# A change to a kernel

A Trainium2 kernel in Tile. Each change is traced through the code before it is run; then its result is given, and at the end why.

## The inputs

From the reference program:

~~~python
D_MODEL = 1024
BATCH = 1
SEQ = 1024
DEPTH = 2
D_MIX = D_MODEL
W_CONV = D_MIX // 4
W_GLA = D_MIX // 4
W_MLA = D_MIX // 4
W_CFM = D_MIX // 4
SC_WIDTH = 3
GLA_HEADS = 4
GLA_DV = W_GLA // GLA_HEADS
GLA_DK = GLA_DV // 2
GLA_LOWRANK = 16
GLA_TAU = 16.0
GLA_CHUNK = 64
MLA_HEADS = 4
MLA_V_DIM = W_MLA // MLA_HEADS
MLA_NOPE = 64
MLA_ROPE = 32
MLA_Q_RANK = 256
MLA_KV_RANK = 128
ROPE_BASE = 10000.0
Q_BLOCK = 128
CFM_WIDTH = 31
D_FF = 2816
FFN_CONV_WIDTH = 3
DN_ALPHA = (2.0 * DEPTH) ** 0.25
DN_BETA = (8.0 * DEPTH) ** -0.25
EPS = 1e-5
SPLIT_SIZES = (
    W_CONV, W_CONV, W_CONV,
    GLA_HEADS * GLA_DK, GLA_HEADS * GLA_DK, W_GLA, W_GLA,
    GLA_LOWRANK, GLA_LOWRANK,
    MLA_Q_RANK, MLA_KV_RANK, MLA_ROPE,
    2 * W_CFM,
)
D_IN = sum(SPLIT_SIZES)
kernel_name = 'hybrid_parallel_groups_deepnorm_encoder'
_drawn_inputs = setup_inputs
def setup_inputs(seed: int = 0) -> dict:
    key = jax.random.key(seed)
    ks = jax.random.split(key, 32)
    L = DEPTH
    nrm = lambda k, shape, scale: jax.random.normal(k, shape, jnp.float32) * scale
    gain = lambda k, shape: 1.0 + 0.02 * jax.random.normal(k, shape, jnp.float32)
    offsets = jax.random.randint(ks[1], (BATCH, 1), 0, SEQ, dtype=jnp.int32)
    positions = jnp.arange(SEQ, dtype=jnp.int32)[None, :] + offsets
    return {
        'x': jax.random.normal(ks[0], (BATCH, SEQ, D_MODEL), jnp.float32),
        'positions': positions,
        'ln_in_g': gain(ks[2], (D_MODEL,)),
        'ln_in_b': nrm(ks[3], (D_MODEL,), 0.02),
        'w_in': nrm(ks[4], (L, D_MODEL, D_IN), D_MODEL ** -0.5),
        'w_sc_conv': nrm(ks[5], (L, SC_WIDTH, W_CONV), SC_WIDTH ** -0.5),
        'w_gla_a_up': nrm(ks[6], (L, 2, GLA_LOWRANK, GLA_HEADS * GLA_DK), GLA_LOWRANK ** -0.5),
        'b_gla_a': nrm(ks[7], (L, 2, GLA_HEADS * GLA_DK), 0.02),
        'g_gla_head': gain(ks[8], (L, W_GLA)),
        'g_mla_q': gain(ks[9], (L, MLA_Q_RANK)),
        'w_mla_uq': nrm(ks[10], (L, MLA_Q_RANK, MLA_HEADS * (MLA_NOPE + MLA_ROPE)), MLA_Q_RANK ** -0.5),
        'g_mla_kv': gain(ks[11], (L, MLA_KV_RANK)),
        'w_mla_ukv': nrm(ks[12], (L, MLA_KV_RANK, MLA_HEADS * (MLA_NOPE + MLA_V_DIM)), MLA_KV_RANK ** -0.5),
        'w_cfm_dw': nrm(ks[13], (L, CFM_WIDTH, W_CFM), CFM_WIDTH ** -0.5),
        'g_cfm_ln': gain(ks[14], (L, W_CFM)),
        'b_cfm_ln': nrm(ks[15], (L, W_CFM), 0.02),
        'g_branch': gain(ks[16], (L, D_MIX)),
        'w_out': nrm(ks[17], (L, D_MIX, D_MODEL), DN_BETA * D_MIX ** -0.5),
        'ln1_g': gain(ks[18], (L, D_MODEL)),
        'ln1_b': nrm(ks[19], (L, D_MODEL), 0.02),
        'w_ffn_up': nrm(ks[20], (L, D_MODEL, 2 * D_FF), D_MODEL ** -0.5),
        'w_ffn_dw': nrm(ks[21], (L, FFN_CONV_WIDTH, 2 * D_FF), FFN_CONV_WIDTH ** -0.5),
        'w_ffn_down': nrm(ks[22], (L, D_FF, D_MODEL), DN_BETA * D_FF ** -0.5),
        'ln2_g': gain(ks[23], (L, D_MODEL)),
        'ln2_b': nrm(ks[24], (L, D_MODEL), 0.02),
    }
def setup_inputs(seed=0):
    import zlib
    import numpy as np
    out = dict(_drawn_inputs(seed))
    spreads = {}
    factors = {'b_gla_a': 8.0,
     'g_gla_head': 8.0,
     'g_mla_q': 8.0,
     'g_mla_kv': 6.668,
     'g_cfm_ln': 8.0,
     'b_cfm_ln': 8.0,
     'g_branch': 5.643}
    for name, (base, spread) in spreads.items():
        noise = np.random.default_rng([zlib.crc32(name.encode()), seed]).standard_normal(out[name].shape)
        drawn = base * np.exp(spread * noise) if base else spread * noise
        out[name] = __import__('jax').numpy.asarray(drawn.astype(out[name].dtype))
    for name, factor in factors.items():
        out[name] = (out[name] * factor).astype(out[name].dtype)
    return out
~~~

## The kernel

This version passes the check below. Parts that the changes do not touch are left out, as marked.

~~~python
import math
from contextlib import ExitStack
import concourse.bass as bass
import concourse.tile as tile
from concourse import mybir
from concourse.masks import make_identity
from concourse._compat import with_exitstack
F32 = mybir.dt.float32
F32R = mybir.dt.float32r
U8 = mybir.dt.uint8
I32 = mybir.dt.int32
AF = mybir.ActivationFunctionType
# ... lines 13 to 16 left out
P = 128
S = 1024
D = 1024
DEPTH = 2
NT = S // P
NK = D // P
HALF = 512
D_FF = 2816
NFF = D_FF // P
ALPHA = (2.0 * DEPTH) ** 0.25
# ... lines 27 to 29 left out
DV = 64
CH = 32
NC = S // CH
# ... lines 33 to 35 left out
TMW = 2 * 16 + RQ + RKV + ROPE
CFM_W = 31
C_SCB, C_SCC, C_SCH, C_Q, C_K, C_V, C_G, C_TM, C_A, C_GATE = 0, 256, 512, 768, 896, 1024, 1280, 1536, 1984, 2240
# ... lines 39 to 42 left out
def two_pi_parts(n=6, bits=8):
# ... lines 44 to 47 left out
    for _ in range(n):
        m, e = math.frexp(rest)
        c = math.ldexp(math.floor(m * 2 ** bits), e - bits)
        parts.append(c)
        rest -= c
    return parts
def rr(ap, dims, off=0):
    return bass.AP(tensor=ap.tensor, offset=ap.offset + off, ap=[list(ap.ap[0])] + [list(d) for d in dims])
class Net:
    def __init__(self, ctx, tc):
        self.tc = tc
        self.nc = nc = tc.nc
        ec = ctx.enter_context
# ... lines 61 to 68 stand in the diff
        self.n = 0
        self.ident = self.cpool.tile([P, P], F32, name="ident")
        make_identity(nc, self.ident)
        self.mhalf = self.cpool.tile([P, NC], F32, name="mhalf")
        nc.vector.memset(self.mhalf, -0.5)
        self.tiny = self.cpool.tile([P, 1], F32, name="tiny")
        nc.vector.memset(self.tiny, 2.0 ** -63)
    def nm(self, s):
        self.n += 1
        return f"{s}_{self.n}"
    def a(self, name, dtype=F32, shape=(P, 2, S)):
        return self.act.tile(list(shape), dtype, tag="a", name=self.nm(name))
    def p2(self, name):
        return self.ps.tile([P, S], F32, tag="p2", bufs=2, name=self.nm(name))
    def hb(self, name):
        return self.ps.tile([P, HALF], F32, tag="hb", bufs=4, name=self.nm(name))
    def sm(self, shape, name, tag=None, bufs=None, dtype=F32):
        kw = {} if bufs is None else {"bufs": bufs}
# ... lines 87 to 96 stand in the diff
            eng.tensor_tensor(lo[:, c], src[:, c], hi[:, c], op=ALU.subtract)
    def split_g(self, src, hi, lo, g):
        nc = self.nc
        nc.scalar.activation(hi, src, AF.Copy, scale=g)
        nc.vector.scalar_tensor_tensor(out=lo, in0=src, scalar=g, in1=hi, op0=ALU.mult, op1=ALU.subtract)
    def raw(self):
        return self.wraw.tile([P, S], F32, tag="raw", name=self.nm("raw"))
    def wtile(self):
        return self.wpool.tile([P, S], F32R, tag="w", name=self.nm("w"))
    def load_rows(self, rows, eng=None, dst=None):
        nc = self.nc
        r = self.raw()
        n = P // len(rows)
        for i, ap in enumerate(rows):
            nc.sync.dma_start(r[i * n:(i + 1) * n, :], ap)
        hi, lo = dst or (self.wtile(), self.wtile())
        self.split(r, hi, lo, eng)
        return hi, lo
    def load_cols(self, w, c0, eng=None):
        nc = self.nc
        r = self.raw()
        nc.sync.dma_start(r.rearrange("p (k m) -> p k m", k=NK),
                          w[:, c0:c0 + P].rearrange("(k p) m -> p k m", p=P))
        hi, lo = self.wtile(), self.wtile()
        self.split(r, hi, lo, eng)
        return hi, lo
    def load_perm(self, w, c0):
        nc = self.nc
        raws = []
        for i in range(2):
            r = self.raw()
            nc.sync.dma_start(r.rearrange("p (k m) -> p k m", k=NK),
                              w[:, c0 + i * P:c0 + (i + 1) * P].rearrange("(k p) m -> p k m", p=P))
            raws.append(r.rearrange("p (k h two v) -> p k h two v", k=NK, h=2, two=2))
        out = []
        for pl in range(2):
            hi, lo = self.wtile(), self.wtile()
            hv, lv = (x.rearrange("p (k i h v) -> p k i h v", k=NK, i=2, h=2) for x in (hi, lo))
            for i in range(2):
# ... lines 136 to 145 stand in the diff
        t = self.sm([P, n], f"rsq{n}")
        nc.gpsimd.tensor_scalar(t, var, eps, None, op0=ALU.add)
        nc.gpsimd.tensor_tensor(out, t, self.mhalf[:, :n], op=ALU.pow)
    def rows_T(self, loads, n, name):
        nc = self.nc
        st = self.raw()
        r = 0
        for ap in loads:
            if len(ap.shape) == 3:
                nc.sync.dma_start(st[r:r + ap.shape[0], :P].rearrange("r (h v) -> r h v", h=ap.shape[1]), ap)
            else:
                nc.sync.dma_start(st[r:r + ap.shape[0], :P], ap)
            r += ap.shape[0]
        assert r == n <= P
        ps = self.hb("rowps")
        nc.tensor.transpose(ps[:, :n], st[:n, :P], self.ident[:n, :n])
        out = self.cpool.tile([P, n], F32, tag=name, name=self.nm(name))
        nc.vector.tensor_copy(out, ps[:, :n])
        return out
    def norm(self, x, g, b, eps, last=False):
        nc = self.nc
        st = self.sm([P, 2, 6], "st")
        for j in range(2):
            nc.vector.bn_stats(st[:, j, :], x[:, j * HALF:(j + 1) * HALF])
        mv = self.sm([P, 2], "mv")
        nc.vector.bn_aggr(mv, st)
        rs = self.sm([P, 2], "rs")
        nc.vector.tensor_scalar(rs[:, 1:2], mv[:, 0:1], -1.0, None, op0=ALU.mult)
        self.rsqrt(rs[:, 0:1], mv[:, 1:2], eps)
        nc.gpsimd.tensor_tensor(rs[:, 1:2], rs[:, 1:2], rs[:, 0:1], op=ALU.mult)
        c = slice(0, HALF)
        nc.vector.scalar_tensor_tensor(out=x[:, c], in0=x[:, c], scalar=mv[:, 0:1], in1=g[:, c],
                                       op0=ALU.subtract, op1=ALU.mult)
        nc.vector.scalar_tensor_tensor(out=x[:, c], in0=x[:, c], scalar=rs[:, 0:1], in1=b[:, c],
                                       op0=ALU.mult, op1=ALU.add)
        c = slice(HALF, S)
        nc.scalar.activation(x[:, c], x[:, c], AF.Identity, bias=rs[:, 1:2], scale=rs[:, 0:1])
        nc.vector.tensor_tensor(x[:, c], x[:, c], g[:, c], op=ALU.mult)
        (nc.vector if last else nc.gpsimd).tensor_tensor(x[:, c], x[:, c], b[:, c], op=ALU.add)
    def new_hT(self):
        return [[self.hTp.tile([P, NK, HALF], F32R, tag="hT", name=self.nm("hT")) for _ in range(2)]
                for _ in range(2)]
    def to_hT(self, x, t, hT):
        nc = self.nc
        c = (t % 4) * P
        for q in range(2):
            ps = self.hb("tps")
            for k in range(4):
                kk = 4 * q + k
                nc.tensor.transpose(ps[:, k * P:(k + 1) * P], x[:, kk * P:(kk + 1) * P], self.ident)
            hi, lo = (h[:, 4 * q:4 * q + 4, c:c + P] for h in hT[t // 4])
            self.split(ps.rearrange("p (k t) -> p k t", k=4), hi, lo)
    def dense(self, ps, w, hT, halves=(0, 1)):
        nc = self.nc
        whi, wlo = (x.rearrange("p (k m) -> p k m", k=NK) for x in w)
        for f in halves:
            xhi, xlo = hT[f]
            o = ps[:, f * HALF:(f + 1) * HALF]
            for k in range(NK):
                nc.tensor.matmul(o, whi[:, k, :], xhi[:, k, :], start=k == 0, stop=False)
                nc.tensor.matmul(o, whi[:, k, :], xlo[:, k, :], start=False, stop=False)
                nc.tensor.matmul(o, wlo[:, k, :], xhi[:, k, :], start=False, stop=k == NK - 1)
    def dense_g(self, ps, w, hT):
        nc = self.nc
        whi, wlo = (x.rearrange("p (k m) -> p k m", k=NK) for x in w)
        for f in range(2):
            xhi, xlo = hT[f]
            o = ps[:, f * HALF:(f + 1) * HALF]
# ... lines 214 to 224 stand in the diff
        nc.vector.scalar_tensor_tensor(out=out[:, 1:], in0=src[:, :S - 1], scalar=w[0], in1=out[:, 1:],
# ... lines 226 to 281 stand in the diff
        self.C2 = cp.tile([P, NT, ROPE], F32, name="ropeC")
        self.S2 = cp.tile([P, NT, ROPE], F32, name="ropeS")
        hr = ROPE // 2
        ti = self.a("tabi", I32, (P, S))
        tf = self.a("tabf", F32, (P, 2 * S))
        pi_ = ti[:, :NT]
        nc.sync.dma_start(pi_, positions.rearrange("o (t p) -> p (o t)", p=P))
        pf = tf[:, :NT]
        nc.vector.tensor_copy(pf, pi_)
        fr = tf[:, NT:NT + hr]
        for j in range(hr):
            nc.gpsimd.memset(fr[:, j:j + 1], INV_FREQ[j])
        x, k = (tf[:, 128 * i:128 * (i + 1)].rearrange("p (t r) -> p t r", t=NT) for i in (1, 2))
        nc.vector.tensor_tensor(x, pf.unsqueeze(2).broadcast_to([P, NT, hr]),
                                fr.unsqueeze(1).broadcast_to([P, NT, hr]), op=ALU.mult)
        magic = 1.5 * 2.0 ** 23
        nc.vector.tensor_scalar(k, x, 1.0 / (2 * math.pi), magic, op0=ALU.mult, op1=ALU.add)
        nc.vector.tensor_scalar(k, k, -magic, None, op0=ALU.add)
        for c in two_pi_parts():
            nc.vector.scalar_tensor_tensor(out=x, in0=k, scalar=-c, in1=x, op0=ALU.mult, op1=ALU.add)
# ... lines 302 to 304 left out
        nc.vector.tensor_scalar(self.S2[:, :, :hr], self.S2[:, :, hr:], -1.0, None, op0=ALU.mult)
        nc.vector.scalar_tensor_tensor(out=k, in0=x, scalar=-1.0, in1=x, op0=ALU.mult, op1=ALU.max)
        nc.vector.tensor_scalar(k, k, -1.0, math.pi / 2, op0=ALU.mult, op1=ALU.add)
        nc.scalar.activation(self.C2[:, :, :hr], k, AF.Sin)
        nc.vector.tensor_copy(self.C2[:, :, hr:], self.C2[:, :, :hr])
    def masks(self):
        nc = self.nc
        self.msk = []
        ti = self.a("mski", I32, (P, S))
        tf = self.a("mskf", F32, (P, S))
# ... lines 315 to 319 left out
        for m in (1, 2, 4, 8, 16):
            k = self.cpool.tile([P, CH], U8, name=f"mask{m}")
            lo, hi = tf[:, :CH], tf[:, CH:2 * CH]
            nc.vector.tensor_scalar(lo, row, m, None, op0=ALU.is_ge)
            nc.vector.tensor_scalar(hi, row, 2 * m, None, op0=ALU.is_lt)
            nc.vector.tensor_tensor(k, lo, hi, op=ALU.mult)
            self.msk.append(k)
# ... lines 327 to 347 left out
    def tm_weights(self, w_in, between):
        nc = self.nc
        out = []
        for c in range(4):
# ... lines 352 to 354 left out
            hl = self.a("tmw", F32R, (P, 2, 2, TMW))
# ... lines 356 to 360 left out
    def tm_tile(self, t, hT, tw, dbuf, gk):
# ... lines 362 to 364 left out
        xhi, xlo = hT[t // 4]
# ... lines 366 to 386 left out
    def finalize(self, y, g, dst, wide=False):
# ... lines 388 to 409 left out
        for q in range(S // w):
            fs = slice(q * w, (q + 1) * w)
# ... lines 412 to 423 left out
    def gates(self, A, gaT, was, biases):
        nc = self.nc
        E, Z = self.a("gE"), self.a("gZ")
        for d in range(2):
            for f in range(2):
                fs = slice(f * HALF, (f + 1) * HALF)
# ... lines 430 to 446 left out
    def gla(self, dense, gaT, wup, rows, holder, fill):
# ... lines 448 to 451 left out
        nc.scalar.activation(qs, dense(C_Q), AF.Copy, scale=DK ** -0.5)
# ... lines 453 to 455 left out
        A = self.a("glaA")
# ... lines 457 to 468 left out
        def blocks(lhs, rhs, half):
# ... lines 470 to 506 left out
        V = holder['V']
        St = [self.a("St", F32, (P, NC, DV)) for _ in range(2)]
        def dstate(d, quarter):
# ... lines 510 to 518 left out
            for i in (range(8) if d == 0 else range(7, -1, -1)):
                c = quarter * 8 + i
                src = ps[:, i * DV:(i + 1) * DV]
                if (d == 0 and c == 0) or (d == 1 and c == NC - 1):
                    nc.vector.tensor_copy(St[d][:, c], src)
                else:
                    T = (TAf, TAb)[d]
# ... lines 526 to 533 left out
        for qt in range(4):
            ps = self.hb("ops")
            for i in range(8):
                c = qt * 8 + i
                cs = slice(c * CH, (c + 1) * CH)
                ops = [(Sm, lambda q: rr(V[q, 0, cs], [[S, 2], [1, CH]]))]
# ... lines 540 to 584 left out
    def cfm_finish(self, acc, rows):
# ... lines 586 to 588 left out
        rs = self.sm([P, NT], "crs", bufs=2)
        nb = self.sm([P, NT], "cnb", bufs=2)
        for q in range(2):
# ... lines 592 to 606 left out
            for t in range(4):
                tt = q * 4 + t
                nc.scalar.activation(xn[:, tt], ps[:, t * 256:(t + 1) * 256], AF.Identity, bias=nb[:, tt:tt + 1],
                                     scale=rs[:, tt:tt + 1])
# ... lines 611 to 623 left out
    def mla_cT(self, dbuf, gk, rows):
# ... lines 625 to 632 left out
        src = gk[:, :, 1]
# ... lines 634 to 639 left out
        for k in (2, 0, 1):
            hl = self.a("cT", F32R)
            for q in range(2):
                fs = slice(q * HALF, (q + 1) * HALF)
# ... lines 644 to 650 left out
    def mla_prep(self, w, side):
# ... lines 652 to 657 left out
        hi, lo = self.wtile(), self.wtile()
# ... lines 659 to 661 left out
        for k in range(2):
            r = self.raw()
            nc.sync.dma_start(r[:, :nw], w['w_mla_uq'][k * P:(k + 1) * P, :])
            hi, lo = self.wtile(), self.wtile()
            self.split(r[:, :nw], hi[:, :nw], lo[:, :nw])
            wq.append((hi[:, :nw], lo[:, :nw]))
        kc = self.hTp.tile([P, NT, NH, QD], F32, tag="hT", name=self.nm("kc"))
        vt = self.hTp.tile([P, NT, NH, 2 * VD], F32R, tag="hT", name=self.nm("vt"))
        qc = self.hTp.tile([P, NT, NH, QD], F32, tag="hT", name=self.nm("qc"))
# ... lines 671 to 701 left out
    def mla_head(self, qc, kc, h, out):
        out += [self.a("qk", F32R) for _ in range(2)]
        for q in range(2):
            fs = slice(q * HALF, (q + 1) * HALF)
# ... lines 706 to 714 left out
    def mla_attn(self, qc, kc, vt, qk0, y):
# ... lines 716 to 719 left out
        def scores(h, t):
# ... lines 721 to 728 left out
            for f in range(2):
                fs = slice(f * HALF, (f + 1) * HALF)
# ... lines 731 to 743 left out
                    pt = self.hTp.tile([P, 2, NK, 2 * P], F32R, tag="hT", name=self.nm("pT"))
# ... lines 745 to 779 left out
    def mixer_in(self, hT, w, rows, gk, spill, dbuf):
        nc = self.nc
        w_in = w['w_in']
# ... lines 783 to 789 left out
        taps = [None]
# ... lines 791 to 800 left out
        def work():
# ... lines 802 to 809 left out
            acc = hold['acc'] = self.a("cfacc")
            taps[0] = self.cfm_conv(u, acc, rows['cfm'])
            V = self.a("V")
# ... lines 813 to 848 left out
        while step(W, 16):
            step(M)
        while step(M):
            pass
        while step(taps[0]):
            pass
        return self.finalize(ya, rows['ga'], spill[0:256]), hold['acc']
    def _dense1(self, w_in, c0, hT):
        wt = self.pre.pop(c0, None) or self.load_cols(w_in, c0, self.nc.gpsimd)
        ps = self.p2("dn")
        self.dense(ps, wt, hT)
        return ps
    def w_out_rows(self, w_out, kt, dst=None):
        if kt // 2 == 1:
            rows = [w_out[256 + hh * 64 + (kt % 2) * 32:256 + hh * 64 + (kt % 2) * 32 + 32, :] for hh in range(4)]
        else:
            rows = [w_out[kt * P:(kt + 1) * P, :]]
        return self.load_rows(rows, None if dst else self.nc.gpsimd, dst)
    def w_out_ahead(self, w_out, spill):
        nc = self.nc
        ws, ys = {}, {}
        self.wo = ws, ys
        for kt in range(4):
            ws[kt] = self.w_out_rows(w_out, kt)
            yield 0
        for kt in range(4):
            if kt % 2 == 0:
                hl = self.hTp.tile([P, 2, 2, S], F32R, tag="hT", name=self.nm("yhl"))
            src = self.raw()
            nc.sync.dma_start(src, spill[kt * P:(kt + 1) * P, :])
            ys[kt] = hl[:, kt % 2]
            self.split(src, ys[kt][:, 0], ys[kt][:, 1])
            yield 1
    def w_out(self, yc, acc, w_out, rows, h, hsp, before_last):
        nc = self.nc
        ws, ys = self.wo
        def tile(t, kts):
            c = slice(t * P, (t + 1) * P)
            for f in range(2):
                fs = slice(f * HALF, (f + 1) * HALF)
                ps = self.hb("wop")
                for i, kt in enumerate(kts):
                    y = ys[kt]
                    self.mm3(ps, (y[:, 0, c], y[:, 1, c]), (ws[kt][0][:, fs], ws[kt][1][:, fs]), i == 0,
                             i == len(kts) - 1)
                nc.vector.scalar_tensor_tensor(out=h[t][:, fs], in0=ps, scalar=1.0 / ALPHA, in1=h[t][:, fs],
                                               op0=ALU.mult, op1=ALU.add)
                next(R, None)
# ... lines 897 to 903 stand in the diff
            halves((4, 5), yc)
            yield
            for kt in (6, 7):
                wt = self.a("wo", F32R)
                ws[kt] = self.w_out_rows(w_out, kt, (wt[:, 0], wt[:, 1]))
            yd = yield from self.cfm_finish(acc, rows)
            yield from self.finalize((yd[:, 0], yd[:, 1]), rows['gd'], None, True)
            halves((6, 7), yd)
        R = rest()
        for kts in ((0, 1), (2, 3)):
            for t in range(NT):
                if kts[0] == 0 and t % 2 == 0:
                    hp = self.a("h")
                    for i in range(2):
                        h.append(hp[:, i])
                        nc.sync.dma_start(hp[:, i], hsp[(t + i) * P:(t + i + 1) * P, :])
                tile(t, kts)
            if kts[0] == 0:
                for kt in (4, 5):
# ... lines 923 to 929 stand in the diff
    def run(self, x, positions, ln_in, layers, out):
        nc = self.nc
        LAG = 2
        nxt = {}
        def start(l):
            if l == DEPTH:
                return
            w = layers[l]
            if l == 0:
# ... lines 939 to 950 stand in the diff
            hp = self.a("h")
            for i in range(2):
                h.append(hp[:, i])
                for f in range(2 if t == 0 else 1):
                    fs = slice(f * HALF, (f + 1) * HALF) if t == 0 else slice(0, S)
# ... lines 956 to 973 stand in the diff
                self.norm(h[t], *nxt['gb'], eps)
                nc.sync.dma_start(nxt['hsp'][t * P:(t + 1) * P, :], h[t])
            lagged(src, head, lambda t: self.to_hT(h[t], t, nxt['hT']),
                   lambda t: self.tm_tile(t, nxt['hT'], nxt['tw'], nxt['dbuf'], nxt['gk']))
            rows = self.layer_rows(w)
            if l == 0:
                self.rope_tables(positions)
                self.masks()
            hsp, dbuf, spill, gk, hT = (nxt[k] for k in ('hsp', 'dbuf', 'spill', 'gk', 'hT'))
            side, acc = self.mixer_in(hT, w, rows, gk, spill, dbuf)
            att = self.mla_prep(w, side)
            ahead = self.w_out_ahead(w['w_out'], spill)
            yc = self.a("yc")
            for i, _ in enumerate(self.mla_attn(*att, yc)):
                next(side, None)
                if 8 <= i < 24 and i % 4 == 0 or i >= 3 * NT + 2 and i % 2 == 0:
                    next(ahead, None)
            for _ in ahead:
# ... lines 992 to 1006 stand in the diff
                nc.sync.dma_start(out[t * P:(t + 1) * P, fs], h[t][:, fs])
_PER_LAYER = ['w_in', 'w_sc_conv', 'w_gla_a_up', 'b_gla_a', 'g_gla_head', 'g_mla_q', 'w_mla_uq', 'g_mla_kv',
              'w_mla_ukv', 'w_cfm_dw', 'g_cfm_ln', 'b_cfm_ln', 'g_branch', 'w_out', 'ln1_g', 'ln1_b',
              'w_ffn_up', 'w_ffn_dw', 'w_ffn_down', 'ln2_g', 'ln2_b']
@with_exitstack
def kernel_body(ctx: ExitStack, tc: tile.TileContext, x, positions, ln_in_g, ln_in_b, *rest):
    *params, out = rest
    net = Net(ctx, tc)
    layers = [{n: p[l] for n, p in zip(_PER_LAYER, params)} for l in range(DEPTH)]
    net.run(x.rearrange("b s d -> (b s) d"), positions, (ln_in_g, ln_in_b), layers,
            out.rearrange("b s d -> (b s) d"))
_INS = ['x', 'positions', 'ln_in_g', 'ln_in_b'] + _PER_LAYER
_OUTS = [((1, S, D), 'float32')]
def kernel(**inputs):
    import numpy as _np
    import concourse.bacc as _bacc
# ... lines 1023 to 1029 stand in the diff
        arrays[f"in_{name}_dram"] = a
        args.append(nc.dram_tensor(f"in_{name}_dram", a.shape, _mybir.dt.from_np(a.dtype), kind="ExternalInput").ap())
    for i, (shape, dtype) in enumerate(_OUTS):
        dt = _mybir.dt.from_np(_np.dtype(dtype))
        args.append(nc.dram_tensor(f"out_{i}_dram", shape, dt, kind="ExternalOutput").ap())
    with _tile.TileContext(nc) as tc:
        kernel_body(tc, *args)
    r = _run(nc, [arrays], core_ids=[0])
    got = tuple(r.results[0][f"out_{i}_dram"] for i in range(len(_OUTS)))
    return got[0]
~~~

## The check

Each version is built for the chip and then run in the instruction-level simulator with its race detector on. The run must end, and the outputs must be finite and agree with the reference within bounds. A version can fail by a data race, a semaphore race, a deadlock, NaN or inf, wrong values, a read of memory that it has not written, or a refusal by the build. The simulator fills memory that was never written with NaN and refuses most reads of bytes that still belong to an earlier tile. Tile gives a tile its slot at its first write; tiles of one tag take their slots in the order in which the code first writes them, while other ready work may be reordered; a deadlock over slots is found when the kernel is built. The race detector takes semaphore waits and drains, with what follows from them, as order. Queue order serves between TensorE's matmuls and transposes, except in the row-tile case below; on another engine it does not order a compute instruction's write after an earlier compute instruction's read, whatever the distance. It also counts as data races, when nothing orders them, two engines on one PSUM bank and 32-partition quadrant, reads included; two matmuls from different row tiles of one tiling mode into one bank and quadrant; and two Pool instructions in which different Q7 cores both read or both write the same 16 partitions, the cores being counted from each operand's start partition. A wait on an engine's compute instruction covers its earlier compute instructions. Most reads of SBUF or PSUM bytes last written under another tensor's name are refused, padding included.

## Change 1, to the kernel above

~~~diff
--- before.py
+++ after.py
@@ -61,8 +61,9 @@
         self.cpool = ec(tc.tile_pool(name="const", bufs=1))
         self.small = ec(tc.tile_pool(name="small", bufs=4))
         self.wraw = ec(tc.tile_pool(name="wraw", bufs=3))
+        self.sums = ec(tc.tile_pool(name="sums", bufs=4))
         self.wpool = ec(tc.tile_pool(name="wsplit", bufs=8))
-        self.act = ec(tc.tile_pool(name="act", bufs=11))
+        self.act = ec(tc.tile_pool(name="act", bufs=12))
         self.hTp = ec(tc.tile_pool(name="hT", bufs=4))
         self.ps = ec(tc.tile_pool(name="ps", bufs=1, space=PSUM))
         self.dp = ec(tc.tile_pool(name="spill", bufs=2, space=DRAM))
@@ -87,10 +88,10 @@
         return self.small.tile(list(shape), dtype, tag=tag or name, name=self.nm(name), **kw)
     def split(self, src, hi, lo, eng=None):
         nc = self.nc
-        nc.scalar.copy(hi, src)
+        first = nc.scalar.copy(hi, src)
         if eng is None:
             nc.vector.tensor_tensor(lo, src, hi, op=ALU.subtract)
-            return
+            return first
         n = 4 if len(src.shape) == 2 and src.shape[1] == S else 1
         for i in range(n):
             c = slice(i * src.shape[1] // n, (i + 1) * src.shape[1] // n)
@@ -136,10 +137,10 @@
                 self.split(raws[i][:, :, :, pl, :], hv[:, :, i], lv[:, :, i], nc.gpsimd)
             out.append((hi, lo))
         return out
-    def load_gb(self, g, b):
+    def load_gb(self, g, b, eng=None):
         t = self.a("gb")
         for i, v in enumerate((g, b)):
-            self.nc.sync.dma_start(t[:, i], v.partition_broadcast(P))
+            (eng or self.nc.sync).dma_start(t[:, i], v.partition_broadcast(P))
         return t[:, 0], t[:, 1]
     def rsqrt(self, out, var, eps, n=1):
         nc = self.nc
@@ -214,11 +215,11 @@
             for k in range(NK):
                 self.mm3(o, (whi[:, k, :], wlo[:, k, :]), (xhi[:, k, :], xlo[:, k, :]), k == 0, k == NK - 1)
                 yield
-    def mm3(self, o, a, b, start, stop):
-        nc = self.nc
-        nc.tensor.matmul(o, a[0], b[0], start=start, stop=False)
-        nc.tensor.matmul(o, a[0], b[1], start=False, stop=False)
-        nc.tensor.matmul(o, a[1], b[0], start=False, stop=stop)
+    def mm3(self, o, a, b, start, stop, goes_on=False):
+        nc = self.nc
+        nc.tensor.matmul(o, a[0], b[0], start=start, stop=False, skip_group_check=goes_on)
+        nc.tensor.matmul(o, a[0], b[1], start=False, stop=False, skip_group_check=goes_on)
+        nc.tensor.matmul(o, a[1], b[0], start=False, stop=stop, skip_group_check=goes_on)
     def conv3(self, out, src, w):
         nc = self.nc
         nc.scalar.activation(out, src, AF.Copy, scale=w[1])
@@ -226,56 +227,264 @@
                                        op0=ALU.mult, op1=ALU.add)
         nc.vector.scalar_tensor_tensor(out=out[:, :S - 1], in0=src[:, 1:], scalar=w[2], in1=out[:, :S - 1],
                                        op0=ALU.mult, op1=ALU.add)
-    def ffn(self, h, hT, w_up, w_dw, w_down, before_last, blocks):
-        nc = self.nc
-        dw01 = self.rows_T([w_dw[t].rearrange("(i p) -> i p", p=P) for t in range(2)], 88, "dw01")
-        dw2 = self.rows_T([w_dw[2].rearrange("(i p) -> i p", p=P)], 44, "dw2")
-        def taps(i):
-            return dw01[:, i:i + 1], dw01[:, 44 + i:45 + i], dw2[:, i:i + 1]
-        def pair(i):
-            uv = self.a("uv")
-            ws = [self.load_cols(w_up, c * P) for c in (i, i + NFF)]
-            pss = [self.p2("ups") for _ in range(2)]
-            if i == 0:
-                for f in range(2):
-                    for ps, w in zip(pss, ws):
-                        self.dense(ps, w, hT, (f,))
-            for j in range(2):
-                if i:
-                    self.dense(pss[j], ws[j], hT)
-                self.conv3(uv[:, j], pss[j], taps(i + j * NFF))
-            g, v = uv[:, 0], uv[:, 1]
-            nc.scalar.activation(g, g, AF.Silu)
-            nc.vector.tensor_tensor(g, g, v, op=ALU.mult)
-            hl = self.a("ghl", F32R)
-            self.split(g, hl[:, 0], hl[:, 1])
-            return hl
-        def load_down(first, n):
-            return [self.load_rows([w_down[(first + j) * P:(first + j + 1) * P, :]]) for j in range(n)]
-        def down(gs, ws):
-            for t in range(NT):
+    def t_unit(self, src, dst, c):
+        nc = self.nc
+        ps = self.hb("tps")
+        for k in range(4):
+            nc.tensor.transpose(ps[:, k * P:(k + 1) * P], src[:, k * P:(k + 1) * P], self.ident)
+        self.split(ps.rearrange("p (k t) -> p k t", k=4), dst[0][:, :, c], dst[1][:, :, c])
+    def t_new(self, big):
+        if big:
+            t = self.hTp.tile([P, 2, 4, HALF], F32R, tag="hT", name=self.nm("T"))
+            return t[:, 0], t[:, 1]
+        return [self.a("T", F32R, (P, 4, HALF)) for _ in range(2)]
+    def t_first(self, h, t, T):
+        lo, hi = slice(0, HALF), slice(HALF, S)
+        c = slice((t % 4) * P, (t % 4 + 1) * P)
+        if t == 0:
+            T['B11'], T['B21'] = self.t_new(True), self.t_new(True)
+        if t == 4:
+            T['B22'], T['T1'] = self.t_new(True), self.t_new(True)
+        if t < 4:
+            self.t_unit(h[t][:, lo], T['B11'], c)
+            self.t_unit(h[t][:, hi], T['B21'], c)
+            return
+        x, y = h[t - 4], h[t]
+        eng = self.nc.gpsimd if t < 6 else self.nc.vector
+        eng.tensor_tensor(x[:, lo], y[:, lo], x[:, lo], op=ALU.subtract)
+        self.t_unit(y[:, hi], T['B22'], c)
+        self.t_unit(x[:, lo], T['T1'], c)
+    def t_rest(self, h, T):
+        nc = self.nc
+        lo, hi = slice(0, HALF), slice(HALF, S)
+        for t in range(4):
+            x, y = h[t], h[t + 4]
+            nc.vector.tensor_tensor(y[:, lo], y[:, hi], y[:, lo], op=ALU.subtract)
+            nc.gpsimd.tensor_tensor(y[:, hi], y[:, hi], x[:, lo], op=ALU.subtract)
+            nc.gpsimd.tensor_tensor(x[:, hi], x[:, hi], y[:, hi], op=ALU.subtract)
+        for n in ('T3', 'T2', 'T4'):
+            T[n] = self.t_new(False)
+            for t in range(4):
+                src = {'T3': h[t + 4][:, lo], 'T2': h[t + 4][:, hi], 'T4': h[t][:, hi]}[n]
+                self.t_unit(src, T[n], slice(t * P, (t + 1) * P))
+                yield
+    ORDER = ('P1', 'P2', 'P6', 'P5', 'P7', 'P3', 'P4')
+    EARLY = ('P1', 'P2', 'P5', 'P3', 'P6', 'P7', 'P4')
+    SUM_AT = dict(P1='P5', P2='P6', P6='P7', P7='P3')
+    RIGHT = dict(P1='B11', P2='B21', P3='B22', P4='T4', P5='T1', P6='T2', P7='T3')
+    def up_setup(self, w_up, w_dw, T, gsp):
+        self.U = dict(w_up=w_up, T=T, gsp=gsp, raw={}, sums={}, ops={}, ps={}, out={}, done=set(), conv=[])
+        U = self.U
+        U['dw01'] = self.rows_T([w_dw[t].rearrange("(i p) -> i p", p=P) for t in range(2)], 88, "dw01")
+        U['dw2'] = self.rows_T([w_dw[2].rearrange("(i p) -> i p", p=P)], 44, "dw2")
+    def up_load(self, i):
+        if i >= NFF:
+            return
+        rs = []
+        for c in (i, i + NFF):
+            r = self.raw()
+            self.nc.sync.dma_start(r.rearrange("p (k m) -> p k m", k=NK),
+                                   self.U['w_up'][:, c * P:(c + 1) * P].rearrange("(k p) m -> p k m", p=P))
+            rs.append(r)
+        self.U['raw'][i] = rs
+    def up_sum(self, i, n):
+        if i >= NFF:
+            return
+        g, v = self.U['raw'][i]
+        q = self.U['sums']
+        A = dict(A11=g[:, :HALF], A12=g[:, HALF:], A21=v[:, :HALF], A22=v[:, HALF:])
+        if n in ('P1', 'P2', 'P4'):
+            q[i, n] = A[dict(P1='A11', P2='A12', P4='A22')[n]]
+            return
+        o = q[i, n] = self.sums.tile([P, HALF], F32, tag="sum", name=self.nm("sum"))
+        if n == 'P5':
+            x, y, op = A['A21'], A['A22'], ALU.add
+        elif n == 'P6':
+            x, y, op = q[i, 'P5'], A['A11'], ALU.subtract
+        elif n == 'P7':
+            x, y, op = A['A11'], A['A21'], ALU.subtract
+        else:
+            x, y, op = A['A12'], q[i, 'P6'], ALU.subtract
+        self.nc.gpsimd.tensor_tensor(o, x, y, op=op)
+    def up_op(self, i, n):
+        if i >= NFF:
+            return
+        t = self.wpool.tile([P, 2, HALF], F32R, tag="w", name=self.nm("w"))
+        self.split(self.U['sums'][i, n], t[:, 0], t[:, 1])
+        self.U['ops'][i, n] = t
+    def up_prod(self, i, n):
+        U = self.U
+        if i not in U['ps']:
+            z = self.p2("uwz")
+            U['ps'][i] = self.hb("ux"), z[:, :HALF], z[:, HALF:]
+        bank = dict(P1=0, P6=0, P7=0, P4=0, P2=1, P5=2, P3=2)[n]
+        ps = U['ps'][i][bank]
+        w = U['ops'].pop((i, n)).rearrange("p l (k m) -> p l k m", k=4)
+        xhi, xlo = U['T'][self.RIGHT[n]]
+        for k in range(4):
+            self.mm3(ps, (w[:, 0, k, :], w[:, 1, k, :]), (xhi[:, k, :], xlo[:, k, :]),
+                     k == 0 and n in ('P1', 'P2', 'P5'), k == 3, n not in ('P1', 'P2', 'P5'))
+    def up_take(self, i, n):
+        U, nc = self.U, self.nc
+        if i not in U['out']:
+            U['out'][i] = self.a("u")
+        u = U['out'][i]
+        bank = dict(P1=0, P6=0, P7=0, P4=0, P2=1, P5=2, P3=2)[n]
+        ps = U['ps'][i][bank]
+        f, half = dict(P1=(0, 0), P2=(0, 0), P6=(0, 1), P3=(0, 1), P5=(1, 1), P7=(1, 1), P4=(1, 0))[n]
+        o = u[:, f, half * HALF:(half + 1) * HALF]
+        if (i, f, half) in U['done']:
+            nc.vector.tensor_tensor(o, ps, o, op=ALU.add)
+        else:
+            U['done'].add((i, f, half))
+            nc.scalar.copy(o, ps)
+    def up_conv(self, i):
+        nc, U = self.nc, self.U
+        u, v = U['out'].pop(i), self.a("uv")
+        tp = [(U['dw01'][:, c:c + 1], U['dw01'][:, 44 + c:45 + c], U['dw2'][:, c:c + 1]) for c in (i, i + NFF)]
+        def centre(j):
+            nc.scalar.activation(v[:, j], u[:, j], AF.Copy, scale=tp[j][1])
+        def left(j):
+            nc.vector.scalar_tensor_tensor(out=v[:, j, 1:], in0=u[:, j, :S - 1], scalar=tp[j][0], in1=v[:, j, 1:],
+                                           op0=ALU.mult, op1=ALU.add)
+        def right(j):
+            nc.vector.scalar_tensor_tensor(out=v[:, j, :S - 1], in0=u[:, j, 1:], scalar=tp[j][2], in1=v[:, j, :S - 1],
+                                           op0=ALU.mult, op1=ALU.add)
+        centre(0)
+        left(0)
+        yield
+        centre(1)
+        yield
+        right(0)
+        yield
+        nc.scalar.activation(v[:, 0], v[:, 0], AF.Silu)
+        left(1)
+        yield
+        yield
+        yield
+        right(1)
+        yield
+        nc.vector.tensor_tensor(v[:, 0], v[:, 0], v[:, 1], op=ALU.mult)
+        nc.sync.dma_start(U['gsp'][i * P:(i + 1) * P, :], v[:, 0])
+        yield
+    def up_step(self, i, n, ahead):
+        self.up_prod(i, n)
+        for g in list(self.U['conv']):
+            if next(g, 'end') == 'end':
+                self.U['conv'].remove(g)
+        for a in ahead:
+            if n in self.SUM_AT:
+                self.up_sum(a[0], self.SUM_AT[n])
+            if n in ('P1', 'P2', 'P4'):
+                self.up_sum(*a)
+            self.up_op(*a)
+        self.up_take(i, n)
+    def up_begin(self):
+        for i in range(2):
+            self.up_load(i)
+        for n in self.EARLY[:2]:
+            for i in range(2):
+                self.up_sum(i, n)
+                self.up_op(i, n)
+    def up_early(self, t_stage, t_rest):
+        P_ = self.up_prod
+        for i in range(2):
+            P_(i, 'P1')
+            P_(i, 'P2')
+            t_stage(6 + i)
+        R = t_rest()
+        ops = [('P5', 0), ('P5', 1), ('P3', 0), ('P3', 1), ('P6', 0), ('P6', 1), ('P7', 0), ('P7', 1), ('P4', 0), ('P4', 1)]
+        for i in range(2):
+            for n in ('P5', 'P6', 'P3', 'P7', 'P4'):
+                self.up_sum(i, n)
+        for n, i in ops[:4]:
+            self.up_op(i, n)
+        for i in range(2):
+            for n in ('P1', 'P2'):
+                self.up_take(i, n)
+        self.up_load(2)
+        for j, (n, i) in enumerate(ops):
+            if j == 4:
+                for _ in R:
+                    pass
+            elif j < 4:
+                for _ in range(3):
+                    next(R, None)
+            P_(i, n)
+            if j + 4 < len(ops):
+                self.up_op(ops[j + 4][1], ops[j + 4][0])
+            self.up_take(i, n)
+        self.U['conv'].append(self.up_conv(0))
+        self.U['conv'].append(self.up_conv(1))
+        for n in ('P1', 'P2', 'P5', 'P6', 'P7', 'P3', 'P4'):
+            self.up_sum(2, n)
+        for n in self.ORDER:
+            self.up_op(2, n)
+    def up_all(self):
+        for i in range(2, NFF):
+            self.up_load(i + 1)
+            for s, n in enumerate(self.ORDER):
+                self.up_step(i, n, [(i + 1, n)])
+            self.U['conv'].append(self.up_conv(i))
+        while self.U['conv']:
+            for g in list(self.U['conv']):
+                if next(g, 'end') == 'end':
+                    self.U['conv'].remove(g)
+    def down(self, gsp, w_down, h, h1sp, before, before_last):
+        nc = self.nc
+        def take(f, half):
+            rg, rw = self.raw(), self.raw()
+            nc.sync.dma_start(rg[:, :HALF], gsp[f * P:(f + 1) * P, half * HALF:(half + 1) * HALF])
+            nc.sync.dma_start(rw, w_down[f * P:(f + 1) * P, :])
+            g = self.wpool.tile([P, 2, HALF], F32R, tag="w", name=self.nm("w"))
+            self.split(rg[:, :HALF], g[:, 0], g[:, 1])
+            hi, lo = self.wtile(), self.wtile()
+            self.split(rw, hi, lo)
+            return g, hi, lo
+        for half in range(2):
+            acc = []
+            for t in range(4):
+                if t < 2:
+                    p = self.p2("dps")
+                    acc.append((p[:, :HALF], p[:, HALF:]))
+                else:
+                    acc.append((self.hb("dps"), self.hb("dps")))
+            def mm(t, f, op):
+                g, hi, lo = op
                 c = slice(t * P, (t + 1) * P)
-                for f in range(2):
-                    fs = slice(f * HALF, (f + 1) * HALF)
-                    ps = self.hb("dps")
-                    for j, (g, w) in enumerate(zip(gs, ws)):
-                        self.mm3(ps, (g[:, 0, c], g[:, 1, c]), (w[0][:, fs], w[1][:, fs]), j == 0, j == len(gs) - 1)
-                    nc.vector.scalar_tensor_tensor(out=h[t][:, fs], in0=ps, scalar=1.0 / ALPHA, in1=h[t][:, fs],
+                for d in range(2):
+                    fs = slice(d * HALF, (d + 1) * HALF)
+                    self.mm3(acc[t][d], (g[:, 0, c], g[:, 1, c]), (hi[:, fs], lo[:, fs]), f == 0, f == NFF - 1)
+            def evict(t):
+                x = h[half * 4 + t]
+                for d in range(2):
+                    fs = slice(d * HALF, (d + 1) * HALF)
+                    nc.vector.scalar_tensor_tensor(out=x[:, fs], in0=acc[t][d], scalar=1.0 / ALPHA, in1=x[:, fs],
                                                    op0=ALU.mult, op1=ALU.add)
-                yield t
-        pend, first = None, 0
-        for B in blocks:
-            gs = []
-            for j in range(B):
-                gs.append(pair(first + j))
-                if j == min(B, 2) - 1 and pend is not None:
-                    for _ in down(pend[1], load_down(pend[0], len(pend[1]))):
-                        pass
-            pend = first, gs
-            first += B
-        ws = load_down(pend[0], len(pend[1]))
-        before_last()
-        yield from down(pend[1], ws)
+            if half == 0:
+                for t in range(0, NT, 2):
+                    hp = self.a("h")
+                    for i in range(2):
+                        h.append(hp[:, i])
+                        nc.sync.dma_start(hp[:, i], h1sp[(t + i) * P:(t + i + 1) * P, :])
+            last = 2 * half
+            for f in range(NFF - last):
+                op = take(f, half)
+                for t in range(4):
+                    mm(t, f, op)
+                if half == 1:
+                    if f == 0:
+                        before()
+                    yield f // 2 if f < 8 and f % 2 == 0 else None
+            ops = [take(f, half) for f in range(NFF - last, NFF)]
+            if half == 1:
+                before_last()
+            for t in range(4):
+                for j, op in enumerate(ops):
+                    mm(t, NFF - last + j, op)
+                evict(t)
+                if half == 1:
+                    yield 4 + t
     def rope_tables(self, positions):
         nc = self.nc
         cp = self.cpool
@@ -897,7 +1106,7 @@
         def halves(kts, y):
             for j, kt in enumerate(kts):
                 hl = self.a("yhl", F32R)
-                self.split(y[:, j], hl[:, 0], hl[:, 1])
+                self.cut = self.split(y[:, j], hl[:, 0], hl[:, 1])
                 ys[kt] = hl
         def rest():
             yield from self.finalize((yc[:, 0], yc[:, 1]), rows['gc'], None, True)
@@ -923,7 +1132,8 @@
                     ws[kt] = self.w_out_rows(w_out, kt)
         for _ in R:
             pass
-        before_last()
+        with self.tc.issue_after(self.cut.ins):
+            before_last()
         for t in range(NT):
             tile(t, (4, 5, 6, 7))
             yield t
@@ -939,12 +1149,14 @@
                 load_x(0)
             nxt.update(gb=g_b(l))
             tw = self.tm_weights(w['w_in'], [(lambda t=t: load_x(t)) for t in (2, 4, 6)] if l == 0 else [])
-            self.pre = {c: self.load_cols(w['w_in'], c) for c in (C_Q, C_K)}
             hsp = self.dp.tile([S, D], F32, tag="hsp", name=self.nm("hsp"))
             dbuf = self.dp.tile([S, RQ + RKV], F32, tag="tmsp", name=self.nm("tmsp"))
             spill = self.dp.tile([D, S], F32, tag="ysp", name=self.nm("ysp"))
             gk = self.sm([P, NT, 2, ROPE], "gk", bufs=1)
             nxt.update(tw=tw, hsp=hsp, dbuf=dbuf, spill=spill, gk=gk, hT=self.new_hT())
+        def start_cols(l):
+            if l < DEPTH:
+                self.pre = {c: self.load_cols(layers[l]['w_in'], c) for c in (C_Q, C_K)}
         def g_b(l):
             return self.load_gb(*ln_in) if l == 0 else self.load_gb(layers[l - 1]['ln2_g'], layers[l - 1]['ln2_b'])
         def load_x(t):
@@ -956,18 +1168,25 @@
                     nc.sync.dma_start(hp[:, i, fs], x[(t + i) * P:(t + i + 1) * P, fs])
         def lagged(src, *stages):
             lags = (0, LAG, LAG + 1)
+            born = []
             n = 0
-            for n, t in enumerate(src):
-                for st, lag in zip(stages, lags):
-                    if n >= lag:
-                        st(n - lag)
-            for n in range(NT, NT + lags[len(stages) - 1]):
-                for st, lag in zip(stages, lags):
-                    if 0 <= n - lag < NT:
-                        st(n - lag)
+            def tick():
+                for t, at in born:
+                    for st, lag in zip(stages, lags):
+                        if n - at == lag:
+                            st(t)
+            for t in src:
+                if t is not None:
+                    born.append((t, n))
+                tick()
+                n += 1
+            for _ in range(lags[len(stages) - 1]):
+                tick()
+                n += 1
         h = []
         src, eps = range(NT), EPS
         start(0)
+        start_cols(0)
         for l in range(DEPTH):
             w = layers[l]
             def head(t):
@@ -992,15 +1211,30 @@
                 pass
             gb1 = []
             h = []
-            hT1 = self.new_hT()
             eps = EPS / ALPHA ** 2
-            lagged(self.w_out(yc, acc, w['w_out'], rows, h, hsp,
-                              lambda w=w, gb1=gb1: gb1.append(self.load_gb(w['ln1_g'], w['ln1_b']))), lambda t: self.norm(h[t], *gb1[0], eps),
-                   lambda t: self.to_hT(h[t], t, hT1))
-            src = self.ffn(h, hT1, w['w_ffn_up'], w['w_ffn_dw'], w['w_ffn_down'], lambda l=l: start(l + 1),
-                           [2] * 11 if l + 1 < DEPTH else [2] * 9 + [4])
+            T = {}
+            h1sp = self.dp.tile([S, D], F32, tag="h1sp", name=self.nm("h1sp"))
+            gsp = self.dp.tile([D_FF, S], F32, tag="gsp", name=self.nm("gsp"))
+            h1 = h
+            def norm1(t):
+                self.norm(h1[t], *gb1[0], eps)
+                nc.sync.dma_start(h1sp[t * P:(t + 1) * P, :], h1[t])
+            for t in self.w_out(yc, acc, w['w_out'], rows, h, hsp,
+                                lambda w=w, gb1=gb1: gb1.append(self.load_gb(w['ln1_g'], w['ln1_b'], self.nc.scalar))):
+                norm1(t)
+                if t == 3:
+                    self.up_setup(w['w_ffn_up'], w['w_ffn_dw'], T, gsp)
+                    self.up_begin()
+                if t >= LAG:
+                    self.t_first(h1, t - LAG, T)
+            self.up_early(lambda t: self.t_first(h1, t, T), lambda: self.t_rest(h1, T))
+            self.up_all()
+            h = []
+            src = self.down(gsp, w['w_ffn_down'], h, h1sp, lambda l=l: start(l + 1), lambda l=l: start_cols(l + 1))
         gb = g_b(DEPTH)
         for t in src:
+            if t is None:
+                continue
             self.norm(h[t], *gb, eps, t == NT - 1)
             for f in range(2):
                 fs = slice(f * HALF, (f + 1) * HALF)
@@ -1023,7 +1257,7 @@
     import concourse.tile as _tile
     from concourse import mybir as _mybir
     from concourse.bass_utils import run_bass_kernel_spmd as _run
-    nc = _bacc.Bacc("TRN2", target_bir_lowering=False, num_devices=1)
+    nc = _bacc.Bacc("TRN2", target_bir_lowering=False, num_devices=1, dynamic_dma_scratch_size=512)
     arrays, args = {}, []
     for name in _INS:
         a = _np.ascontiguousarray(inputs[name])
~~~

### Trace

**Step 1, the diff in order.**
- Pools: new `sums` (bufs=4, [P,512] fp32), `act` 11 to 12.
- `split` returns its ACT copy when `eng` is None.
- `load_gb` takes a queue.
- `mm3` gains `skip_group_check`.
- `ffn` is replaced by a seven-product up projection (`t_*`, `up_*`) and a two-pass `down` through DRAM `gsp`.
- `w_out` puts `before_last` under `issue_after(self.cut.ins)`.
- `start` loses the C_Q/C_K loads to `start_cols`.
- `lagged` accepts None ticks.
- `run` adds `h1sp`, `gsp`, `norm1`.
- DMA scratch is set to 512.

**Step 2, algebra.** Do seven products rebuild W·h? A11 and A12 are the K halves of the g columns; A21 and A22 those of v. `t_first` leaves T1 = B12−B11 in `x[:, lo]`. `t_rest` gives T3 = B22−B12 in y lo, T2 = B22−T1 in y hi, and B21−T2 in x hi, called T4. The left sums are P5: A21+A22, P6: that −A11, P7: A11−A21, P3: A12−(P6 sum). Bank 0 gathers P1, +P6, +P7, +P4; bank 1 holds P2; bank 2 holds P5, then +P3.
Takes: (0,0) = P1+P2 = C11. (0,1) = (P1+P6)+(P5+P3) = C12. (1,1) = P5+(P1+P6+P7) = C22. (1,0) = P1+P6+P7+P4 = C21, the sign fitting because T4 is negated. The early order P5, P3, P6, P7, P4 keeps each bank's prefixes, and `done` selects copy or add. The algebra closes.

**Step 3, PSUM bits.** Does a later product overwrite? `start` is set only for P1, P2, P5, each first in its own bank: `ux` is one bank and `z` is two. The Trainium skill's PSUM page says that a matmul without `first_mm` adds where the bit is set, and that stop has no effect. ACT and DVE takes leave the bits alone, so P6 adds to P1. Reads between products are same-tile accesses, ordered by Tile by bank. `tensor_tensor(o, ps, o)` has one PSUM input, which is legal.

**Step 4, PSUM slots.** Early: ux0 and ux1 take two hb slots, leaving two for `tps`; uwz0 and uwz1 take both p2 slots. Trip i=2 needs a p2 after tile 0's takes, all emitted earlier. `down` uses 2 p2 (4 banks) and 4 hb: exactly eight. In half 1 all hb are held from f=0 to `evict`, while tile 0 reaches `to_hT` at n=2. Can those transposes block the matmuls for f=3 on? The dps tiles are first written at f=0, before any tps, and no later matmul of `down` needs a tps result. Other ready work may pass, so the transposes move behind the evicts. The remaining road to a cycle would be a shared raw or w tile in `tm_tile` waiting on PSUM ahead of `take`; those lines are left out.

**Step 5, raw and sum slots.** `up_begin` loads g0, v0, g1, v1 into three raw slots. v1 needs g0 released: its readers are ops P1, P2 of 0 and sums P6, P3, P7 of 0. None needs v1, and four sum slots hold the four sums of i=0.
Then P5(1) takes a fifth: op P5(0) releases one. P6(1): op order is P5(0), P5(1), P3(0), P3(1), P6(0), so P3(0)'s slot comes free first. P3(1) takes P5(1)'s, freed by op P5(1) and sum P6(1). P7(1) takes P3(1)'s after its op. Slots come from a free pool, so this progresses; a strict rotation would have stalled P6(1) on P6(0).
g2 takes g1's slot, and v2 v0's after op P4(0). In a middle trip, i=10, the four sums of 11 are spaced by `SUM_AT`, and P6's lasts until P3's sum. At i=21 the load, sums and ops return early.

**Step 6, w slots.** At t=3 kt 4 and 5 hold four, plus four from `up_begin`: eight. Steady: seven ops of i plus one of i+1, each prod releasing one before the next op. In `down`'s tail, f=20 and f=21 hold six and `start_cols` wants four; the matmuls releasing the six need nothing of the four.

**Step 7, act and hT slots.** Early worst case: h 4, u 2, T3/T2/T4 6, total 12. The uv tiles come after the h transposes are done. Trip i=2: T 6, u0, u1, u2, v0, v1 = 11. Steady: 6 + u(i), u(i+1), v(i), v(i−1) = 10, since a conv takes eight steps against seven per trip. In `w_out`: h 4, yhl 4, wo 2, yd, gb = 12. hT: B11, B21, B22, T1 fill four; `new_hT` is first written after the last product. In half 1: h 4, gb, tmw 4 = 9.

**Step 8, moved reads.** `norm1` stores h[t] to `h1sp` before h is overwritten by T1, T3, T2; the write after the DMA read is tracked by Tile. Rows 0 to 3 are stored before `up_begin`'s loads; v1's wait on SP cannot hold the stores that t=4..7's T1 needs. `h1sp` is read back whole, tiles 0..7. `gsp` row i is stored after the multiply; `take` reads only `rg[:, :HALF]`, which it wrote. `U['T']` is the same dict filled later; R is drained at j=4 before P6 needs T2.

**Step 9, lagged and start.** Half 1 yields 0, None, 1, None, 2, None, 3, then None to f=19, then 4..7 at n=20..23. Tile 7 gets `to_hT` at n=25 and `tm_tile` at 26, within three extra ticks. `before()` runs before the first yield, so `nxt['gb']` and `hT` exist. For the last layer `start` and `start_cols` return, and the None entries are skipped.

**Step 10, conv.** v = u·w1, left and right with w0 and w2; Silu after right(0), product after right(1). Indices c, 44+c match `dw01`.

**Step 11, space.** act +8192, sums +8192; scratch, if it was 16384, drops by 15872: net 512 bytes worse. Large pools now: 98304+65536+12288+32768+8192 = 217088, against about 228,700, leaving about 11,600 for const and small, whose sum cannot be formed from the printed lines. No printed DMA is issued from the Pool queue, so a small descriptor scratch is not exercised here.

**Step 12, engines and ordering.** Pool operands are all SBUF starting at partition 0, so cores keep their own partitions. The DVE inputs start in one quadrant. `issue_after` with `load_gb` on ACT places the DMA behind `cut`, which R has already set; cut does not depend on gb.

**Step 13, weighing.** No fault is established. The riskiest new access is the transposes wanting hb in half 1, closed by every dps tile being first written at f=0. Residual risks are unseen `tm_tile` slots and the about 11,600 bytes. The forecast is a pass.

Verdict before the run: it passes the check (chance of passing: 80 in 100).

### Result

The version passed the check. It also gave the right result on a Trainium2 chip.

## Why change 1 passed

A near version produced NaN or inf:

~~~text
NonfiniteError: hsp_1245_10063 has 131072 nan elements, 100%
~~~

From that version to this one:

~~~diff
--- before.py
+++ after.py
@@ -470,10 +470,10 @@
             last = 2 * half
             for f in range(NFF - last):
-                if half == 1 and f == 1:
-                    before()
                 op = take(f, half)
                 for t in range(4):
                     mm(t, f, op)
                 if half == 1:
+                    if f == 0:
+                        before()
                     yield f // 2 if f < 8 and f % 2 == 0 else None
             ops = [take(f, half) for f in range(NFF - last, NFF)]
~~~

The easiest place to break was the hand-over to layer 1 in the second pass of `down`. The loop in `run` normalises a tile as soon as the generator yields it. `head` then looks up `*nxt['gb']` and `nxt['hsp']`, which `start(l + 1)` rebinds through `nxt.update(...)`. So `start` must run before tile 0 is yielded.

Here `if f == 0: before()` stands directly above `yield f // 2 ...`, so the first yield finds the new bindings. The near version called `before()` at `f == 1`, after the yield for f=0. Tile 0 was therefore normalised with layer 0's `gb`, and its store went to layer 0's `hsp`. Rows 0 to 127 of the new `hsp` were never written.

The message fits: 131072 elements are 128 × 1024, one tile, and all are NaN, as the simulator fills unwritten memory. The refused access is likely the reload `hsp[(t + i) * P:(t + i + 1) * P, :]` in `w_out`; the message does not name it. Only the norm stage was hit: `to_hT` of tile 0 comes two ticks later, after `start`. In the kernel before the change, `before_last()` preceded `yield from down`.

The rule comes from the code, a dictionary read at call time, and the NaN fill from the check.

The trace in hindsight. The forecast was right. Step 9 decided it: "`before()` runs before the first yield". It says the entries "exist", though in layer 0 old entries exist either way; what counts is that they are layer 1's. Step 13 ranked the PSUM slots of half 1 as riskiest and passed over this spot. 

The pass settles the open doubts of step 4 (slots of the unseen `tm_tile`) and step 11 (whether const and small fit in the about 11,600 bytes left): the build accepted both. Those two rested on left-out lines. The chip run gave the right result as well.

To carry over. When a generator hands tiles to a consumer that reads rebindable state such as `nxt['hsp']`, check that the rebinding call runs before the first yield, not merely before the second trip; stale entries exist and hide the error.
